# A change to a kernel

A Trainium2 kernel in raw Bass. Each change is traced through the code before it is run; then its result is given, and at the end why.

## The inputs

From the reference program:

~~~python
D_MODEL = 1024
BATCH = 1
SEQ = 1024
DEPTH = 1
CTX_LEN = 256
GRID_W = 64
N_MOD = 9
EPS = 1e-6
D_FF = 2816
ATTN_HEADS = 8
ATTN_KV_HEADS = 2
HEAD_DIM = 64
ROPE_AXIS_DIM = HEAD_DIM // 2
ROPE_THETA = 10000.0
BLOCK_Q = 128
GLA_HEADS = 4
GLA_DK = 64
GLA_DV = 128
GLA_RANK = 16
GLA_GATE_NORM = 16.0
GLA_CHUNK = 64
ATTN_Q_W = ATTN_HEADS * HEAD_DIM
ATTN_KV_W = ATTN_KV_HEADS * HEAD_DIM
GLA_K_W = GLA_HEADS * GLA_DK
GLA_V_W = GLA_HEADS * GLA_DV
N_BRANCH = 2
IN_SIZES = (ATTN_Q_W, ATTN_KV_W, ATTN_KV_W, GLA_K_W, GLA_K_W, GLA_V_W, GLA_V_W, 2 * GLA_RANK, N_BRANCH * D_MODEL)
IN_SPLITS = tuple(int(v) for v in np.cumsum(IN_SIZES)[:-1])
IN_WIDTH = int(sum(IN_SIZES))
kernel_name = "hybrid_gqa_gla_macaron_dit_layer"
_drawn_inputs = setup_inputs
def setup_inputs(seed: int = 0) -> dict:
    key = jax.random.key(seed)
    ks = jax.random.split(key, 19)
    def nrm(k, shape, scale):
        return jax.random.normal(k, shape, jnp.float32) * scale
    D = D_MODEL
    return {
        "x": nrm(ks[0], (BATCH, SEQ, D), 1.0),
        "c": nrm(ks[1], (BATCH, D), 1.0),
        "ctx": nrm(ks[2], (BATCH, CTX_LEN, D), 1.0),
        "c_ctx": nrm(ks[3], (D,), 1.0),
        "w_mod": nrm(ks[4], (DEPTH, D, N_MOD * D), 0.5 * D ** -0.5),
        "b_mod": nrm(ks[5], (DEPTH, N_MOD * D), 0.02),
        "g_norm": 1.0 + nrm(ks[6], (DEPTH, 3, D), 0.02),
        "w_ffn_up": nrm(ks[7], (DEPTH, 2, D, 2 * D_FF), D ** -0.5),
        "w_ffn_down": nrm(ks[8], (DEPTH, 2, D_FF, D), D_FF ** -0.5),
        "w_in": nrm(ks[9], (DEPTH, D, IN_WIDTH), D ** -0.5),
        "g_q": 1.0 + nrm(ks[10], (DEPTH, HEAD_DIM), 0.02),
        "g_k": 1.0 + nrm(ks[11], (DEPTH, HEAD_DIM), 0.02),
        "w_decay": nrm(ks[12], (DEPTH, 2, GLA_RANK, GLA_K_W), GLA_RANK ** -0.5),
        "b_decay": nrm(ks[13], (DEPTH, 2, GLA_K_W), 0.1),
        "g_gla": 1.0 + nrm(ks[14], (DEPTH, GLA_DV), 0.02),
        "w_branch": nrm(ks[15], (DEPTH, N_BRANCH, ATTN_Q_W, D), ATTN_Q_W ** -0.5),
        "b_gate": nrm(ks[16], (DEPTH, N_BRANCH * D), 0.1),
        "w_out": nrm(ks[17], (DEPTH, D, D), D ** -0.5),
        "g_final": 1.0 + nrm(ks[18], (D,), 0.02),
    }
def setup_inputs(seed=0):
    import zlib
    import numpy as np
    out = dict(_drawn_inputs(seed))
    spreads = {}
    factors = {'ctx': 5.422,
     'c_ctx': 4.585,
     'b_mod': 3.422,
     'g_norm': 8.0,
     'g_q': 8.0,
     'g_k': 8.0,
     'w_decay': 2.808,
     'b_decay': 8.0,
     'g_gla': 8.0,
     'b_gate': 8.0,
     'g_final': 2.904}
    for name, (base, spread) in spreads.items():
        noise = np.random.default_rng([zlib.crc32(name.encode()), seed]).standard_normal(out[name].shape)
        drawn = base * np.exp(spread * noise) if base else spread * noise
        out[name] = __import__('jax').numpy.asarray(drawn.astype(out[name].dtype))
    for name, factor in factors.items():
        out[name] = (out[name] * factor).astype(out[name].dtype)
    return out
~~~

## The kernel

This version passes the check below. Parts that the changes do not touch are left out, as marked.

~~~python
from contextlib import ExitStack
import concourse.bass as bass
from concourse import mybir
import numpy as np
F32 = mybir.dt.float32
F32R = mybir.dt.float32r
I32 = mybir.dt.int32
ALU = mybir.AluOpType
ACT = mybir.ActivationFunctionType
AX_X = mybir.AxisListType.X
P = 128
D = 1024
KT = D // P
SEQ = 1024
CTX = 256
TOK = SEQ + CTX
# ... lines 17 to 19 left out
GLA_HEADS, DK, DV = 4, 64, 128
# ... lines 21 to 26 left out
ALL = LAT + [(1024, 256)]
# ... lines 28 to 35 left out
PANEL0 = 2
CHUNK = 128
N_CHUNKS = TOK // CHUNK
LAT_CHUNKS = SEQ // CHUNK
def shape_constants():
    c = np.zeros((P, N_CONST, P), np.float32)
    i = np.arange(P)
    c[i, K_ID, i] = 1
    c[:, K_ONES] = 1
    c[:, K_BLK] = (i[:, None] // HD == i[None, :] // HD)
    c[i, K_PERM, i ^ (HD // 2)] = 1
    for n in range(N_LEVELS):
        half = CHUNK >> (n + 1)
        same = i[:, None] // (2 * half) == i[None, :] // (2 * half)
        other = (i[:, None] // half) != (i[None, :] // half)
        c[:, K_MASK + n] = same & other
    return c.reshape(P, N_CONST * P)
def rope_tables():
    axis = HD // 2
    freqs = np.float32(ROPE_THETA) ** (-np.arange(0, axis, 2, dtype=np.float32) / np.float32(axis))
    t = np.arange(SEQ)
    row, col = (t // GRID_W).astype(np.float32), (t % GRID_W).astype(np.float32)
    ang = np.concatenate([row[:, None] * freqs, col[:, None] * freqs], axis=-1).astype(np.float32)
    d = np.arange(P)
    sign = np.where(d % HD < HD // 2, -1, 1).astype(np.float32)
    cos, sin = np.cos(ang).T, np.sin(ang).T
    return np.stack([cos[d % axis], sin[d % axis] * sign[:, None]]).astype(np.float32)
def build(nc, x, c, ctx_in, c_ctx, w_mod, b_mod, g_norm, w_ffn_up, w_ffn_down, w_in, g_q, g_k,
          w_decay, b_decay, g_gla, w_branch, b_gate, w_out, g_final, consts, rope, out):
    stack = ExitStack()
    base = 16512
    def at(name, kb, shape, dt=F32):
        return nc.alloc_sbuf_tensor_at(name, [P, *shape], dt, offset=base + int(kb * 1024))
    def sem(name):
        return stack.enter_context(nc.semaphore(name))
    h0 = at("h0", 0, [KT, TOK])
# ... lines 72 to 77 stand in the diff
    wh, wl = at("wh", 148, [2, 1024], F32R), at("wl", 156, [2, 1024], F32R)
    silu_a = at("silu_a", 164, [3, 512])
    prod = at("prod", 170, [2, 512])
    sq = at("sq", 174, [2, 512])
    rstd = at("rstd", 178, [TOK])
    cols_a, cols_b = at("cols_a", 183, [P]), at("cols_b", 183.5, [16])
    modv = at("modv", 184, [72, 2])
    coef = at("coef", 184.75, [3, KT, 2])
    gates = at("gates", 185, [3, KT, 2])
    silu_c = at("silu_c", 185.25, [KT, 2])
    cst = at("cst", 185.5, [N_CONST, P])
    vec_a, vec_b = at("vec_a", 193, [P]), at("vec_b", 193.5, [P])
    norm_t = at("norm_t", 193, [2, 512])
    y_rows = at("y_rows", 104, [2, D])
    h1 = at("h1", 40, [KT, SEQ])
    n1h, n1l = at("n1h", 0, [KT, SEQ], F32R), at("n1l", 72, [KT, SEQ], F32R)
    hidh1, hidl1 = at("hidh1", 120, [2, SEQ], F32R), at("hidl1", 128, [2, SEQ], F32R)
    y_fin = at("y_fin", 0, [KT, SEQ])
    eps = cols_b[:, B_ROWS:B_ROWS + 1]
    ident = cst[:, K_ID, :]
    ones = cst[:, K_ONES, :]
    psum = stack.enter_context(nc.psum_tensor("psum", [P, 8 * 512], F32))
    ps = [psum[:, 512 * i:512 * (i + 1)] for i in range(8)]
    raw_loaded = [sem("raw_loaded0"), sem("raw_loaded1")]
    panel_split = sem("panel_split")
    panel_used = sem("panel_used")
    vec_loaded = sem("vec_loaded")
    const_loaded = sem("const_loaded")
    rows_loaded = [sem(f"rows_loaded{i}") for i in range(TOK // P)]
    cols_ready = sem("cols_ready")
    cols_copied = sem("cols_copied")
    turned = sem("turned")
    turn_evac_v, turn_evac_s = sem("turn_evac_v"), sem("turn_evac_s")
    silu_c_done = sem("silu_c_done")
    mod_loaded = [sem(f"mod_loaded{i}") for i in range(3)]
    mod_product = sem("mod_product")
    mod_copied, mod_turned = sem("mod_copied"), sem("mod_turned")
    mod_evac = sem("mod_evac")
    coef_done = sem("coef_done")
    out_stored = [sem("out_stored0"), sem("out_stored1")]
    fin_turned, fin_evac_v, fin_evac_s = sem("fin_turned"), sem("fin_evac_v"), sem("fin_evac_s")
    def split_panel(dve, p, n=1024):
        q, par = p
        dve.wait_ge(raw_loaded[par], 16 * q)
        dve.wait_ge(panel_used, 2 * q + par - 1)
        nc.vector.tensor_copy(wh[:, par, 0:n], raw[:, par, 0:n]).then_inc(panel_split, 1)
        dve.wait_ge(panel_split, 4 * q + 2 * par + 1)
        nc.vector.tensor_tensor(wl[:, par, 0:n], raw[:, par, 0:n], wh[:, par, 0:n].bitcast(F32),
                                ALU.subtract).then_inc(panel_split, 1)
    def pn(p):
        return (p // 2, p % 2)
    def load_panel(sp, p, dst, src):
        q, par = p
        sp.wait_ge(panel_split, 4 * q + 2 * par - 2)
        sp.dma_start(dst, src).then_inc(raw_loaded[par], 16)
    def wait_panel(pe, p):
        q, par = p
        pe.wait_ge(panel_split, 4 * q + 2 * par + 2)
    def three(pe, o, hi_w, lo_w, hi_x, lo_x, first, last):
        pe.matmul(o, hi_w, hi_x, start=first, stop=False)
        pe.matmul(o, hi_w, lo_x, start=False, stop=False)
# ... lines 139 to 144 stand in the diff
            (vec_a[A_BMOD:A_BMOD + 72, :], rows(b_mod[0])),
            (vec_a[A_GNORM:A_GNORM + 24, :], g_norm[0].rearrange("i (r c) -> (i r) c", c=P)),
            (vec_a[A_GFINAL:A_GFINAL + 8, :], rows(g_final)),
            (vec_a[A_BGATE:A_BGATE + 16, :], rows(b_gate[0])),
            (vec_a[A_C:A_C + 8, :], rows(c[0])),
            (vec_b[B_CCTX:B_CCTX + 8, :], rows(c_ctx)),
            (vec_b[B_BDEC:B_BDEC + 4, :], b_decay[0].rearrange("i (r c) -> (i r) c", c=P)),
            (vec_b[B_GGLA:B_GGLA + 1, :], g_gla),
            (vec_b[B_GQ:B_GQ + 1, 0:HD], g_q), (vec_b[B_GQ:B_GQ + 1, HD:P], g_q),
            (vec_b[B_GK:B_GK + 1, 0:HD], g_k), (vec_b[B_GK:B_GK + 1, HD:P], g_k),
        ]
        sp.dma_start(cst[:, :, :], consts.rearrange("p (n c) -> p n c", c=P)).then_inc(const_loaded, 16)
        for dst, src in vec:
            sp.dma_start(dst, src).then_inc(vec_loaded, 16)
# ... lines 159 to 171 stand in the diff
        pe.wait_ge(vec_loaded, 16 * N_VEC_DMA)
        pe.transpose(ps[7][:, 0:P], vec_a[:, :], ident).then_inc(cols_ready, 1)
        pe.transpose(ps[7][:, P:P + B_ROWS], vec_b[0:B_ROWS, :], ident[0:B_ROWS, 0:B_ROWS]).then_inc(cols_ready, 1)
        for i in range(TOK // P):
            pe.wait_ge(rows_loaded[i], 16)
            for q in range(2):
                u = 2 * i + q
                if u >= 6:
                    pe.wait_ge(turn_evac_s if q else turn_evac_v, (u - 6) // 2 + 1)
                for k in range(4):
                    mm = pe.transpose(ps[u % 6][:, k * P:(k + 1) * P],
                                      x_rows[:, i, (4 * q + k) * P:(4 * q + k + 1) * P], ident)
                mm.then_inc(turned, 1)
        pe.wait_ge(silu_c_done, 2)
        pe.wait_ge(cols_copied, 3)
        pe.wait_ge(turn_evac_v, 10)
        pe.wait_ge(turn_evac_s, 10)
    def mod_pe(pe, blocks, to_turn):
        def turn(n):
            pe.wait_ge(mod_copied, n + 1)
            for q in range(4):
                m = 4 * (n % MOD_GROUP) + q
                mm = pe.transpose(ps[3 + n // MOD_GROUP][:, 2 * m:2 * m + 2],
                                  mod_row[0:2, n % 2, q * P:(q + 1) * P], ident[0:2, 0:2])
            mm.then_inc(mod_turned, 1)
        for n in blocks:
            if n >= 2:
                pe.wait_ge(mod_copied, n - 1)
            for half in range(2):
# ... lines 201 to 207 stand in the diff
                turn(n - 2)
        for n in blocks[-2:]:
            if n in to_turn:
                turn(n)
    def mod_copy(dve, n):
        dve.wait_ge(mod_product, 2 * (n + 1))
        if n >= 2:
            dve.wait_ge(mod_turned, n - 1)
        nc.vector.tensor_copy(mod_row[0:2, n % 2, :], ps[6 + n % 2][0:2, :]).then_inc(mod_copied, 1)
    def mod_finish(dve, i):
        dve.wait_ge(mod_turned, MOD_GROUP * (i + 1))
        nc.vector.tensor_tensor(modv[:, 24 * i:24 * i + 24, :],
                                ps[3 + i][:, 0:48].rearrange("p (n s) -> p n s", s=2),
                                cols_a[:, A_BMOD + 24 * i:A_BMOD + 24 * i + 24].unsqueeze(2)
                                .to_broadcast([P, 24, 2]), ALU.add).then_inc(mod_evac, 1)
        dve.wait_ge(mod_evac, i + 1)
        nc.vector.scalar_tensor_tensor(
            coef[:, i, :, :], modv[:, 8 * (3 * i + 1):8 * (3 * i + 2), :], 1.0,
            cols_a[:, A_GNORM + 8 * i:A_GNORM + 8 * i + 8].unsqueeze(2).to_broadcast([P, 8, 2]),
            ALU.add, ALU.mult).then_inc(coef_done, 1)
        nc.vector.tensor_scalar(gates[:, i, :, :], modv[:, 8 * (3 * i + 2):8 * (3 * i + 3), :],
                                1.0 if i == 1 else 0.5, None, ALU.mult).then_inc(coef_done, 1)
    def turn_evac(nc_copy, q, done):
        for i in range(TOK // P):
            u = 2 * i + q
            nc_copy(u, h0[:, 4 * q:4 * q + 4, i * P:(i + 1) * P],
                    ps[u % 6][:, :].rearrange("p (k t) -> p k t", k=4)).then_inc(done, 1)
    def load_act(act):
        act.wait_ge(cols_copied, 3)
        nc.scalar.activation(silu_c[:, :, 0], cols_a[:, A_C:A_C + 8], ACT.Silu).then_inc(silu_c_done, 1)
        nc.scalar.activation(silu_c[:, :, 1], cols_b[:, B_CCTX:B_CCTX + 8], ACT.Silu).then_inc(silu_c_done, 1)
        def copy(u, o, i):
            act.wait_ge(turned, u + 1)
            return nc.scalar.activation(o, i, ACT.Copy)
# ... lines 242 to 286 left out
        def pe(self, pe, before=lambda c: None):
            for c, (t0, w) in enumerate(self.chunks):
                before(c)
                for k in range(KT):
                    u = c * KT + k
                    pe.wait_ge(self.sq_done, self.u0 + u + 1)
                    pe.matmul(ps[c][:, 0:w], ones, sq[:, u % 2, 0:w], start=(k == 0), stop=(k == KT - 1))\
                        .then_inc(self.sq_used, 1)
        def dve(self, dve, after=lambda u: None):
# ... lines 296 to 328 left out
    class Ffn:
# ... lines 330 to 362 left out
        def pe(self, pe):
            C = len(self.chunks)
            def body(g, last):
                for j in range(4):
                    t, half = j // 2, j % 2
                    wait_panel(pe, self.panel(g, j))
                    for c, (t0, w) in enumerate(self.chunks):
                        if j == 0:
                            self.norm.normed(pe, c)
                        pe.wait_ge(self.b_free if half else self.a_free, g * (2 * C) + (t * C + c + 1))
                        if j == 1 and c == 2:
                            pe.wait_ge(self.down_free, g * (8 * C) + self.n_down)
                        o = ps[c + 3 * half][:, 0:w]
                        for k in range(KT):
                            mm = three(pe, o, wh[:, self.slot(j), k * P:(k + 1) * P],
                                       wl[:, self.slot(j), k * P:(k + 1) * P],
                                       self.norm.hi[:, k, t0:t0 + w], self.norm.lo[:, k, t0:t0 + w],
                                       k == 0, k == KT - 1)
                        mm.then_inc(self.up_done if c < C - 1 else panel_used, 1)
                for j in range(4, 6):
                    wait_panel(pe, self.panel(g, j))
                    for n in range(4):
                        for c, (t0, w) in enumerate(self.chunks):
                            i = ((j - 4) * 4 + n) * C + c
                            if j == 4 and n == 0:
                                pe.wait_ge(self.hid_done, g * (4 * C) + 2 * (C + c) + 2)
                            pe.wait_ge(self.down_free, g * (8 * C) + (i + 1))
                            o = ps[self.down_banks[i % self.n_down]][:, 0:w]
                            for k in range(2):
                                cols = slice(k * 512 + n * P, k * 512 + (n + 1) * P)
                                mm = three(pe, o, wh[:, self.slot(j), cols], wl[:, self.slot(j), cols],
                                           self.hh[:, k, t0:t0 + w], self.hl[:, k, t0:t0 + w], k == 0, k == 1)
                            mm.then_inc(self.down_done if not (n == 3 and c == C - 1) else panel_used, 1)
            self.run(pe, body)
        def wait_up(self, eng, g, t, half, c):
            C = len(self.chunks)
            if c < C - 1:
                eng.wait_ge(self.up_done, g * (4 * (C - 1)) + ((2 * t + half) * (C - 1) + c + 1))
            else:
                eng.wait_ge(panel_used, g * 6 + (self.panel0 + 2 * t + half + 1))
# ... lines 403 to 412 left out
        def dve(self, dve):
# ... lines 414 to 442 left out
            def body(g, last):
                for j in range(6):
                    if j < 4:
                        split_panel(dve, self.panel(g, j + 1))
# ... lines 447 to 450 left out
                    if j >= 4:
                        residual(g, j, (0,))
                        if not (last and j == 5):
                            split_panel(dve, self.panel(g, j + 1))
# ... lines 455 to 458 left out
    def result_pe(pe, ready):
        for i in range(SEQ // P):
            ready(pe, i)
            for q in range(2):
# ... lines 463 to 465 left out
                for k in range(4):
                    mm = pe.transpose(ps[2 + u % 6][:, k * P:(k + 1) * P],
                                      y_fin[:, 4 * q + k, i * P:(i + 1) * P], ident)
                mm.then_inc(fin_turned, 1)
# ... lines 470 to 491 left out
    vtok = at("vtok", 80, [N_CHUNKS, GLA_HEADS * DV])
# ... lines 493 to 495 left out
    last = at("last", 152, [4, N_CHUNKS])
    elast = at("elast", 152.5, [4, N_CHUNKS])
# ... lines 498 to 542 left out
    saved = [sem(f"saved{i}") for i in range(4)]
    h_saved = sem("h_saved")
    def win_sp(sp, panel0, ffn0, norm):
        w = w_in[0].rearrange("(k p) n -> p k n", p=P)
        for i, (col, width, _, _) in enumerate(win):
            p = panel0 + i
            load_panel(sp, pn(p), raw[:, p % 2, 0:KT * width].rearrange("p (k n) -> p k n", k=KT),
# ... lines 550 to 553 left out
    def win_pe(pe, panel0, norm):
        u = 0
        for i, (_, m, chunks, _) in enumerate(win):
            p = panel0 + i
            wait_panel(pe, pn(p))
            for c, (t0, w) in enumerate(chunks):
# ... lines 560 to 563 left out
                for k in range(KT):
                    cols = slice(k * m, (k + 1) * m)
                    mm = three(pe, ps[u % 8][0:m, 0:w], wh[:, p % 2, cols], wl[:, p % 2, cols],
                               norm.hi[:, k, t0:t0 + w], norm.lo[:, k, t0:t0 + w], k == 0, k == KT - 1)
                mm.then_inc(win_done if c < len(chunks) - 1 else panel_used, 1)
                u += 1
    def win_act(act, panel0):
        act.wait_ge(h_saved, 16)
        inner, kept = 0, sum(len(ch) for _, _, ch, _ in win[:N_KEPT])
        for u, (i, c) in enumerate(win_units):
            _, m, chunks, target = win[i]
            t0, w = chunks[c]
            if c < len(chunks) - 1:
                inner += 1
                act.wait_ge(win_done, inner)
            else:
                act.wait_ge(panel_used, panel0 + i + 1)
            src = ps[u % 8][0:m, 0:w]
            if i < N_KEPT:
                nc.scalar.activation(target(t0, w), src, ACT.Copy).then_inc(win_evac, 1)
                continue
            n = u - kept
            if n >= 4:
                act.wait_ge(saved[n % 4], 16 * (n // 4))
            if target < 4:
                nc.scalar.activation(staged[:, n % 4, :], src, ACT.Silu).then_inc(win_evac, 1)
            else:
                b = A_BGATE + target - 4
                nc.scalar.activation(staged[:, n % 4, :], src, ACT.Sigmoid, bias=cols_a[:, b:b + 1])\
                    .then_inc(win_evac, 1)
            act.wait_ge(win_evac, u + 1)
            act.dma_start(gate_dram[target, :, t0:t0 + w], staged[:, n % 4, :]).then_inc(saved[n % 4], 16)
    def win_dve(dve, panel0):
        for i, (_, width, _, _) in enumerate(win):
            if i >= 1:
                split_panel(dve, pn(panel0 + i), KT * width)
    dec_loaded = sem("dec_loaded")
    dec_zero = sem("dec_zero")
    g_abs, g_exp, g_ln = sem("g_abs"), sem("g_exp"), sem("g_ln")
    g_logit, g_min, g_la = sem("g_logit"), sem("g_min"), sem("g_la")
    g_scan = sem("g_scan")
    g_last, g_elast, g_diff, g_dexp, g_kk = sem("g_last"), sem("g_elast"), sem("g_diff"), sem("g_dexp"), sem("g_kk")
    g_vt, g_vcopy = sem("g_vt"), sem("g_vcopy")
# ... lines 607 to 615 stand in the diff
        b = [9, 8, 7, 6, 5, 4, 3, 2, 1][s]
        fs = [8, 0, 1, 2, 3, 4, 5, 6, 7]
        bs = [8, 7, 6, 5, 4, 3, 2, 1, 0]
        steps.append((0, f, None if s == 0 else fs[s - 1], fs[s]))
        steps.append((1, b, None if s == 0 else bs[s - 1], bs[s]))
    def gla_state_pe(pe, n_win_units):
        pe.wait_ge(win_evac, n_win_units)
        for ch in range(N_CHUNKS):
            if ch >= 2:
                pe.wait_ge(g_vcopy, ch - 1)
            for j in range(4):
                mm = pe.transpose(ps[4 + ch % 2][:, j * P:(j + 1) * P], gv_f[:, j, ch * P:(ch + 1) * P], ident)
            mm.then_inc(g_vt, 1)
        pe.wait_ge(dec_loaded, 32)
        for u, (j, c) in enumerate(dec_units):
            t0, w = ALL[c]
            if u >= 2:
                pe.wait_ge(g_min, u - 1)
            pe.matmul(ps[u % 2][:, 0:w], wdec[0:2 * RANK, j * P:(j + 1) * P], low_f[0:2 * RANK, t0:t0 + w],
                      start=True, stop=True).then_inc(g_logit, 1)
        def turn_keys(s):
            d, ch, _, _ = steps[s]
            if s >= 2:
                pe.wait_ge(g_kcopy, s - 1)
# ... lines 640 to 647 stand in the diff
                turn_keys(s + 1)
            pe.wait_ge(g_kcopy, s + 1)
            if s >= 2:
                pe.wait_ge(g_state, s - 1)
            for hd in (0, 2, 1, 3):
                r = DK * (hd % 2)
                mm = pe.matmul(ps[2 + 2 * (s % 2) + hd % 2][r:r + DK, (hd // 2) * P:(hd // 2 + 1) * P],
                               ktok[:, s % 2, hd * DK:(hd + 1) * DK], vtok[:, ch, hd * DV:(hd + 1) * DV],
                               start=(hd < 2), stop=True, skip_group_check=True)
            mm.then_inc(g_ds, 1)
    def gla_state_act(act):
        for ch in range(N_CHUNKS):
            act.wait_ge(g_vt, ch + 1)
            nc.scalar.activation(vtok[:, ch, :], ps[4 + ch % 2][:, :], ACT.Copy).then_inc(g_vcopy, 1)
        for u, (j, c) in enumerate(dec_units):
            t0, w = ALL[c]
            b = cols_b[:, B_BDEC + j:B_BDEC + j + 1]
            act.wait_ge(g_logit, u + 1)
            nc.scalar.activation(la[:, j, t0:t0 + w], ps[u % 2][:, 0:w], ACT.Abs, bias=b).then_inc(g_abs, 1)
        for j in range(4):
            act.wait_ge(g_abs, 3 * (j + 1))
            nc.scalar.activation(la[:, j, :], la[:, j, :], ACT.Exp, scale=-1.0).then_inc(g_exp, 1)
        for j in range(4):
            act.wait_ge(g_exp, j + 1)
            nc.scalar.activation(la[:, j, :], la[:, j, :], ACT.Ln, bias=1.0).then_inc(g_ln, 1)
        act.wait_ge(g_last, 4)
        nc.scalar.activation(elast[:, :, :], last[:, :, :], ACT.Exp, scale=1.0 / GATE_NORM).then_inc(g_elast, 1)
        for j in range(4):
            act.wait_ge(g_diff, j + 1)
            nc.scalar.activation(dexp[:, j % 2, :], dexp[:, j % 2, :], ACT.Exp, scale=-1.0 / GATE_NORM)\
                .then_inc(g_dexp, 1)
        for s in range(len(steps)):
            act.wait_ge(g_kt, s + 1)
            if s >= 2:
                act.wait_ge(g_ds, s - 1)
            nc.scalar.activation(ktok[:, s % 2, :], ps[s % 2][:, 0:2 * P], ACT.Copy).then_inc(g_kcopy, 1)
    def gla_state_dve(dve):
        nc.vector.memset(wdec[0:2 * RANK, :], 0.0).then_inc(dec_zero, 1)
        for u, (j, c) in enumerate(dec_units):
            t0, w = ALL[c]
            b = cols_b[:, B_BDEC + j:B_BDEC + j + 1]
            dve.wait_ge(g_abs, u + 1)
            nc.vector.tensor_scalar(cum[:, j, t0:t0 + w], ps[u % 2][:, 0:w], b, 0.0, ALU.add, ALU.min)\
                .then_inc(g_min, 1)
        dve.wait_ge(g_min, len(dec_units))
        for j in range(4):
            dve.wait_ge(g_ln, j + 1)
            nc.vector.tensor_tensor(la[:, j, :], cum[:, j, :], la[:, j, :], ALU.subtract).then_inc(g_la, 1)
            dve.wait_ge(g_la, j + 1)
            for ch in range(N_CHUNKS):
                s = slice(ch * P, (ch + 1) * P)
                if j < 2:
                    o, i = cum[:, j, s], la[:, j, s]
# ... lines 701 to 706 stand in the diff
            nc.vector.tensor_copy(last[:, j, :], v[:, :, P - 1] if j < 2 else v[:, :, 0]).then_inc(g_last, 1)
        dve.wait_ge(g_last, 4)
        def decayed_keys(j):
            dve.wait_ge(g_dexp, j + 1)
            nc.vector.tensor_tensor(kk[:, j, :], dexp[:, j % 2, :], gk_f[:, j % 2, :], ALU.mult).then_inc(g_kk, 1)
        for j in range(4):
            v = cum[:, j, :].rearrange("p (n t) -> p n t", t=P)
            if j >= 2:
                dve.wait_ge(g_kk, j - 1)
            nc.vector.tensor_tensor(dexp[:, j % 2, :].rearrange("p (n t) -> p n t", t=P), v,
                                    last[:, j, :].unsqueeze(2).to_broadcast([P, N_CHUNKS, P]),
                                    ALU.subtract).then_inc(g_diff, 1)
# ... lines 719 to 724 stand in the diff
            if s >= 2:
                dve.wait_ge(g_half, 2 * (s - 1))
            for t in range(2):
                for par in range(2):
                    r = slice(DK * par, DK * par + DK)
                    ds = ps[2 + 2 * (s % 2) + par][r, t * P:(t + 1) * P]
                    done = g_state if (t, par) == (1, 1) else g_half
                    if src is None:
                        nc.vector.tensor_copy(states[r, d, dst, t, :], ds).then_inc(done, 1)
                    else:
                        nc.vector.scalar_tensor_tensor(states[r, d, dst, t, :], states[r, d, src, t, :],
                                                       elast[r, 2 * d + t, ch:ch + 1], ds, ALU.mult, ALU.add)\
                            .then_inc(done, 1)
    g_half = sem("g_half")
    g_lq, g_eq, g_qk, g_sc, g_pred, g_oz, g_oc = (sem("g_lq"), sem("g_eq"), sem("g_qk"), sem("g_sc"), sem("g_pred"),
                                                  sem("g_oz"), sem("g_oc"))
    g_qd, g_qde = sem("g_qd"), sem("g_qde")
    N_SCORES = N_LEVELS + 1
    def bank_of(par, cc):
        return 2 * (cc // 2) + par
    def gla_intra_pe(pe):
        for hf in range(2):
            for lv in range(N_SCORES):
                g = hf * N_SCORES + lv
                pe.wait_ge(g_qk, 2 * g + 2)
                if g >= 2:
                    pe.wait_ge(g_pred, 4 * (g - 1))
                if lv == 1 and hf > 0:
                    pe.wait_ge(g_oc, 4 * hf)
                if g == 0:
                    pe.wait_ge(g_state, len(steps))
                for cc in range(4):
                    for hd in range(GLA_HEADS):
                        r, t, par = slice(DK * (hd % 2), DK * (hd % 2) + DK), hd // 2, hd % 2
# ... lines 759 to 762 left out
                        mm = pe.matmul(ps[4 * (lv % 2) + bank_of(par, cc)][:, col:col + P], w, qcs[lv % 2][r, t, tok],
                                       start=True, stop=True)
                mm.then_inc(g_sc, 1)
# ... lines 766 to 769 left out
            for cc in range(4):
                ch = 4 * hf + cc
                for hd in range(GLA_HEADS):
# ... lines 773 to 776 left out
                    for d in range(2):
                        mm = pe.matmul(o, states[r, d, ch, t, :], qdec[r, d, t, cc * P:(cc + 1) * P],
                                       start=False, stop=(d == 1))
            mm.then_inc(g_oz, 1)
# ... lines 781 to 794 left out
    def gla_intra_dve(dve):
        dve.wait_ge(g_state, len(steps))
        def outputs(hf):
            dve.wait_ge(g_oz, hf + 1)
            for cp in range(2):
                for par in range(2):
                    src = ps[4 + 2 * cp + par][:, :].rearrange("p (c t i) -> p t c i", c=2, t=2)
                    dst = gla_o[:, par::2, hf * 512 + cp * 256:hf * 512 + cp * 256 + 256]\
                        .rearrange("p t (c i) -> p t c i", c=2)
                    nc.vector.tensor_copy(dst, src).then_inc(g_oc, 1)
        for n in range(4):
            dve.wait_ge(saved[n], 16 * 10)
        for hf in range(2):
# ... lines 808 to 840 left out
            def take(lv):
                g = hf * N_SCORES + lv
                dve.wait_ge(g_sc, g + 1)
                for b in range(4):
                    par, cp = b % 2, b // 2
                    dst = scores[:, par, 2 * cp:2 * cp + 2, :, :].rearrange("p c t i -> p (c t) i")
                    src = ps[4 * (lv % 2) + b][:, :].rearrange("p (n i) -> p n i", i=P)
                    if lv == 0:
                        if hf > 0:
                            dve.wait_ge(g_oz, hf)
                        nc.vector.tensor_copy(dst, src).then_inc(g_pred, 1)
                    else:
                        dve.wait_ge(g_pred, 4 * g + b - 3)
                        m = cst[:, K_MASK + lv - 1:K_MASK + lv, :].bitcast(I32).to_broadcast([P, 4, P])
                        nc.vector.copy_predicated(dst, m, src).then_inc(g_pred, 1)
# ... lines 856 to 873 left out
    def gla_out_sp(sp):
        for n in range(4):
            sp.wait_ge(saved[n], 16 * 10)
        sp.wait_ge(g_oz, 2)
        sp.dma_start(gz_s[:, :, :], gate_dram[0:4].rearrange("n p t -> p n t")).then_inc(z_loaded, 16)
    def gla_out_act(act):
# ... lines 880 to 891 left out
        for half in range(2):
            act.wait_ge(o_ln, 4 * half + 4)
            r = gla_r[:, 4 * half:4 * half + 4, :]
# ... lines 895 to 932 left out
    def qk_act(act):
        def square(u):
            src, _, w = qk_src(qk_units[u])
            if u >= 2:
                act.wait_ge(k_ss, u - 1)
            nc.scalar.activation(qk_sq[:, u % 2, 0:w], src, ACT.Square).then_inc(k_sq, 1)
# ... lines 939 to 948 left out
        for u, (kind, t, c) in enumerate(qk_units):
            t0, w = ALL[c]
            act.wait_ge(k_rot, u + 1)
            for half in range(2):
                own = slice(HD * half, HD * half + HD)
                other = slice(HD * (1 - half), HD * (1 - half) + HD)
                r = rot[own, u % 2, 0:w]
                if kind == "q":
                    nc.scalar.activation(qs[own, 2 * t + half, t0:t0 + w], r, ACT.Copy).then_inc(k_hi, 1)
                else:
                    for o in (own, other):
                        nc.scalar.activation(kh[o, half, t0:t0 + w], r, ACT.Copy).then_inc(k_hi, 1)
    def qk_pe(pe):
        pe.wait_ge(o_ln, 8)
        for u, (n0, _, n) in enumerate(qk_blocks):
            pe.wait_ge(k_sq, u + 1)
            for b in range(n):
                mm = pe.matmul(ps[0][:, 2 * (n0 + b):2 * (n0 + b) + 2], qk_sq[:, u % 2, b * P:(b + 1) * P],
                               cst[:, K_BLK, ::HD], start=True, stop=True)
            mm.then_inc(k_ss, 1)
        for n in range(3):
            for b in range(4 if n < 2 else 2):
                kt = 4 * n + b
                mm = pe.transpose(ps[4 + n][:, b * P:(b + 1) * P], v_f[:, kt * P:(kt + 1) * P], ident)
            mm.then_inc(v_turned, 1)
        pe.wait_ge(v_lo, 3)
        def spread(u):
# ... lines 976 to 983 left out
            for b in range(n):
                w = (k_r if kind == "k" else q_r)[:, n0 + b, :]
                mm = pe.matmul(ps[u % 4][:, b * P:(b + 1) * P], w, ident, start=True, stop=True)
            mm.then_inc(k_r_done, 1)
# ... lines 988 to 1000 left out
    def qk_dve(dve):
# ... lines 1002 to 1004 left out
        for n in range(3):
            m = 4 if n < 2 else 2
            src = ps[4 + n][:, 0:m * P].rearrange("p (b g d) -> p b g d", b=m, g=2)
            dve.wait_ge(v_turned, n + 1)
            nc.vector.tensor_copy(vv[:, 4 * n:4 * n + m, :, 0, :], src).then_inc(v_hi, 1)
            dve.wait_ge(v_hi, n + 1)
            nc.vector.tensor_tensor(vv[:, 4 * n:4 * n + m, :, 1, :], src,
                                    vv[:, 4 * n:4 * n + m, :, 0, :].bitcast(F32), ALU.subtract).then_inc(v_lo, 1)
        def low(u):
# ... lines 1014 to 1016 left out
            for half in range(2):
                own = slice(HD * half, HD * half + HD)
                other = slice(HD * (1 - half), HD * (1 - half) + HD)
                r = rot[own, u % 2, 0:w]
                if kind == "q":
                    hd = 2 * t + half
                    nc.vector.tensor_tensor(qs[other, hd, t0:t0 + w], r, qs[own, hd, t0:t0 + w].bitcast(F32),
                                            ALU.subtract).then_inc(k_lo, 1)
                else:
                    for o in (own, other):
                        nc.vector.tensor_tensor(kl[o, half, t0:t0 + w], r, kh[own, half, t0:t0 + w].bitcast(F32),
# ... lines 1028 to 1030 left out
        for u, unit in enumerate(qk_units):
            kind, t, c = unit
            src, t0, w = qk_src(unit)
# ... lines 1034 to 1036 left out
            if c == 2:
                nc.vector.scalar_tensor_tensor(rot[:, u % 2, 0:w], src, g, r, ALU.mult, ALU.mult).then_inc(k_rot, 1)
                low(u - 1)
                continue
            nc.vector.scalar_tensor_tensor(qn[:, m % 2, 0:w], src, g, r, ALU.mult, ALU.mult).then_inc(k_norm, 1)
# ... lines 1042 to 1065 left out
    K_TILES = TOK // P
# ... lines 1067 to 1072 left out
    def att_pe(pe):
        pe.wait_ge(k_lo, N_K_LO)
        pe.wait_ge(v_lo, 3)
        def score(i, context):
# ... lines 1077 to 1082 left out
            for t0, w in ALL[2:] if context else LAT:
# ... lines 1084 to 1086 left out
                mm = pe.matmul(o, q, kl[:, kv, t0:t0 + w], start=False, stop=True)
            mm.then_inc(s_ctx if context else s_lat, 1)
        def turn(i, groups):
            pe.wait_ge(exp_lat, i + 1)
            pe.wait_ge(dg_done, i + 1)
            for r in groups:
# ... lines 1093 to 1096 left out
                for kt in range(a, b):
                    mm = pe.matmul(turned_of(i, r)[:, (kt - a) * P:(kt - a + 1) * P],
                                   probs[i % 3][:, kt * P:(kt + 1) * P], diag[:, i % 2, :], start=True, stop=True)
                mm.then_inc(t_done, 1)
        def values(v, tiles):
# ... lines 1102 to 1106 left out
            for kt in tiles:
                w = vv[:, kt, kv, :, :].rearrange("p a d -> p (a d)")
                pe.matmul(o, w, pth[:, v % 2, kt, :], start=(kt == 0), stop=False)
                mm = pe.matmul(o, w, ptl[:, v % 2, kt, :], start=False, stop=(kt == K_TILES - 1))
            if K_TILES - 1 in tiles:
                mm.then_inc(pv_done, 1)
# ... lines 1113 to 1227 left out
    def merge_sp(sp, panel0):
        wb = w_branch[0].rearrange("b (k p) n -> p (b k) n", p=P)
        sp.wait_ge(a_lo, N_PAIR)
        for n in range(KT):
            load_panel(sp, pn(panel0 + n), raw[:, (panel0 + n) % 2, :].rearrange("p (k n) -> p k n", k=KT),
# ... lines 1233 to 1239 left out
        for n in range(KT):
            load_panel(sp, pn(panel0 + KT + n), raw[:, (panel0 + KT + n) % 2, :].rearrange("p (k n) -> p k n", k=KT),
# ... lines 1242 to 1246 left out
    def merge_pe(pe, panel0):
        pe.wait_ge(a_lo, N_PAIR)
        for n in range(KT):
            p = panel0 + n
            wait_panel(pe, pn(p))
            for b, (hi, lo) in enumerate(((ah, al), (glah, glal))):
                for c, (t0, w) in enumerate(LAT):
# ... lines 1254 to 1256 left out
                    for k in range(4):
                        cols = slice((4 * b + k) * P, (4 * b + k + 1) * P)
                        mm = three(pe, ps[u % 8][:, :], wh[:, p % 2, cols], wl[:, p % 2, cols],
                                   hi[:, k, t0:t0 + w], lo[:, k, t0:t0 + w], k == 0, k == 3)
                    mm.then_inc(m_done if (b, c) != (1, 1) else panel_used, 1)
        pe.wait_ge(m_lo, 16)
        for n in range(KT):
            p = panel0 + KT + n
            wait_panel(pe, pn(p))
            for c, (t0, w) in enumerate(LAT):
# ... lines 1267 to 1269 left out
                for k in range(KT):
                    cols = slice(k * P, (k + 1) * P)
                    mm = three(pe, ps[u % 8][:, :], wh[:, p % 2, cols], wl[:, p % 2, cols],
                               mh[:, k, t0:t0 + w], ml[:, k, t0:t0 + w], k == 0, k == KT - 1)
                mm.then_inc(w_done if c == 0 else panel_used, 1)
    def merge_dve(dve, panel0):
        split_panel(dve, pn(panel0))
        for n in range(KT):
            p = panel0 + n
            split_panel(dve, pn(p + 1))
# ... lines 1280 to 1299 left out
        for n in range(KT):
            p = panel0 + KT + n
            if n + 1 < KT:
                split_panel(dve, pn(p + 1))
# ... lines 1304 to 1313 left out
    norm0 = Norm(0, 0, h0, nh0, nl0, ALL)
    ffn0 = Ffn("f0", 0, 0, h0, norm0, hidh0, hidl0, ALL, PANEL0)
    norm1 = Norm(3, 1, h0, nh0, nl0, ALL)
    win_p0 = ffn0.end_panel
    merge_p0 = win_p0 + len(win)
    norm2 = Norm(6, 2, h1, n1h, n1l, LAT)
    ffn1_p0 = merge_p0 + 2 * KT
# ... lines 1321 to 1323 left out
        return lambda eng, c, k: f(eng) if (c, k) == (0, 0) else None
    block = stack.enter_context(nc.Block())
    @block.sync
    def _(sp):
        load_sp(sp)
        ffn0.sp(sp)
        win_sp(sp, win_p0, ffn0, norm1)
        gla_setup_sp(sp)
        gla_out_sp(sp)
        qk_sp(sp)
        merge_sp(sp, merge_p0)
        ffn1.sp(sp)
        result_sp(sp)
    @block.scalar
    def _(act):
        load_act(act)
        def ready0(act):
            act.wait_ge(turn_evac_v, 10)
            act.wait_ge(turn_evac_s, 10)
            act.wait_ge(coef_done, 2)
        norm0.act(act, once(ready0))
        ffn0.act(act)
        norm1.act(act, once(ffn0.wait_end))
        win_act(act, win_p0)
        gla_state_act(act)
        gla_intra_act(act)
        gla_out_act(act)
        qk_act(act)
        att_act(act)
        norm2.act(act, once(lambda a: a.wait_ge(w_res, 16)))
        ffn1.act(act)
        norm3.act(act, once(ffn1.wait_end))
        result_copy(act, 1, lambda o, i: nc.scalar.activation(o, i, ACT.Copy), fin_evac_s)
    @block.tensor
    def _(pe):
# ... lines 1359 to 1367 stand in the diff
        gla_state_pe(pe, len(win_units))
        gla_intra_pe(pe)
        gla_out_pe(pe)
        qk_pe(pe)
        att_pe(pe)
        merge_pe(pe, merge_p0)
        norm2.pe(pe)
        ffn1.pe(pe)
        norm3.pe(pe)
        result_pe(pe, lambda pe, i: pe.wait_ge(norm3.scaled, norm3.u0 + KT * (1 + i // 4)) if i % 4 == 0 else None)
    @block.vector
    def _(dve):
        dve.sem_inc(panel_split, 2 * PANEL0)
        load_dve(dve)
        dve.wait_ge(turn_evac_s, 10)
# ... lines 1383 to 1396 stand in the diff
        norm1.dve(dve)
        win_dve(dve, win_p0)
        dve.wait_ge(win_evac, len(win_units))
        gla_state_dve(dve)
        gla_intra_dve(dve)
        gla_out_dve(dve)
        qk_dve(dve)
        att_dve(dve)
        merge_dve(dve, merge_p0)
        dve.wait_ge(w_res, 16)
        split_panel(dve, pn(ffn1_p0))
        norm2.dve(dve)
        ffn1.dve(dve)
        ffn1.wait_end(dve)
        norm3.dve(dve)
        result_copy(dve, 0, lambda o, i: nc.vector.tensor_copy(o, i), fin_evac_v)
    stack.close()
_INS = ["x", "c", "ctx", "c_ctx", "w_mod", "b_mod", "g_norm", "w_ffn_up", "w_ffn_down", "w_in", "g_q", "g_k",
        "w_decay", "b_decay", "g_gla", "w_branch", "b_gate", "w_out", "g_final"]
_OUTS = [((1, SEQ, D), "float32")]
def kernel(**inputs):
    import numpy as _np
    import concourse.bacc as _bacc
    from concourse import mybir as _mybir
    from concourse.bass_utils import run_bass_kernel_spmd as _run
    nc = _bacc.Bacc("TRN2", target_bir_lowering=False, num_devices=1)
    arrays, args = {}, []
    given = {name: _np.ascontiguousarray(inputs[name]) for name in _INS}
    given["shape_consts"] = shape_constants()
    given["rope_tables"] = rope_tables()
    for name, a in given.items():
        arrays[f"in_{name}_dram"] = a
        args.append(nc.dram_tensor(f"in_{name}_dram", a.shape, _mybir.dt.from_np(a.dtype), kind="ExternalInput").ap())
    for i, (shape, dtype) in enumerate(_OUTS):
# ... lines 1431 to 1436 left out
~~~

## The check

Each version is built for the chip and then run in the instruction-level simulator with its race detector on. The run must end, and the outputs must be finite and agree with the reference within bounds. A version can fail by a data race, a semaphore race, a deadlock, NaN or inf, wrong values, a read of memory that it has not written, or a refusal by the build. The simulator fills memory that was never written with NaN and refuses most reads of bytes that still belong to an earlier tile.

## Change 1, to the kernel above

~~~diff
--- before.py
+++ after.py
@@ -72,6 +72,8 @@
     nh0, nl0 = at("nh0", 40, [KT, TOK], F32R), at("nl0", 80, [KT, TOK], F32R)
     x_rows = at("x_rows", 40, [TOK // P, D])
     mod_raw = [at("mod_raw0", 120, [4, 512]), at("mod_raw1", 128, [4, 512]), at("mod_raw2", 164, [4, 512])]
+    mod_raw_late = [at("mod_raw_late0", 140, [4, 512]), at("mod_raw_late1", 172, [4, 512]),
+                    at("mod_raw_late2", 164, [4, 512])]
     mod_row = at("mod_row", 201, [2, 512])
     hidh0, hidl0 = at("hidh0", 120, [2, TOK], F32R), at("hidl0", 130, [2, TOK], F32R)
     raw = at("raw", 140, [2, 1024])
@@ -139,6 +141,15 @@
         return pe.matmul(o, lo_w, hi_x, start=False, stop=last)
     MOD_BLOCKS = 9 * D // 512
     MOD_GROUP = MOD_BLOCKS // 3
+    MOD_LATE = 4 * MOD_GROUP
+    def mod_slot(p):
+        return (mod_raw if p < MOD_LATE else mod_raw_late)[p % 3]
+    def mod_load(sp, p):
+        n, half = p // 2, p % 2
+        if p >= 3:
+            sp.wait_ge(mod_product, p - 2)
+        src = w_mod[0].rearrange("(k p) n -> p k n", p=P)[:, 4 * half:4 * half + 4, n * 512:(n + 1) * 512]
+        sp.dma_start(mod_slot(p)[:, :, :], src).then_inc(mod_loaded[p % 3], 16)
     def load_sp(sp):
         rows = lambda a: a.rearrange("(r c) -> r c", c=P)
         vec = [
@@ -159,13 +170,8 @@
         for i in range(TOK // P):
             src = x[0, i * P:(i + 1) * P, :] if i < SEQ // P else ctx_in[0, i * P - SEQ:(i + 1) * P - SEQ, :]
             sp.dma_start(x_rows[:, i, :], src).then_inc(rows_loaded[i], 16)
-        mod_v = w_mod[0].rearrange("(k p) n -> p k n", p=P)
-        for p in range(2 * MOD_BLOCKS):
-            n, half = p // 2, p % 2
-            if p >= 3:
-                sp.wait_ge(mod_product, p - 2)
-            sp.dma_start(mod_raw[p % 3][:, :, :], mod_v[:, 4 * half:4 * half + 4, n * 512:(n + 1) * 512])\
-                .then_inc(mod_loaded[p % 3], 16)
+        for p in range(MOD_LATE):
+            mod_load(sp, p)
     N_VEC_DMA = 12
     def load_pe(pe):
         pe.wait_ge(const_loaded, 16)
@@ -201,7 +207,7 @@
                 p = 2 * n + half
                 pe.wait_ge(mod_loaded[p % 3], 16 * (p // 3 + 1))
                 for k in range(4):
-                    mm = pe.matmul(ps[6 + n % 2][0:2, :], silu_c[:, 4 * half + k, :], mod_raw[p % 3][:, k, :],
+                    mm = pe.matmul(ps[6 + n % 2][0:2, :], silu_c[:, 4 * half + k, :], mod_slot(p)[:, k, :],
                                    start=(p % 2 == 0 and k == 0), stop=(p % 2 == 1 and k == 3))
                 mm.then_inc(mod_product, 1)
             if n - 2 in to_turn:
@@ -607,9 +613,16 @@
     g_kt, g_kcopy, g_ds, g_state = sem("g_kt"), sem("g_kcopy"), sem("g_ds"), sem("g_state")
     dec_units = [(j, c) for j in range(4) for c in range(3)]
     def gla_setup_sp(sp):
+        sp.wait_ge(panel_split, 2 * merge_p0)
+        mod_load(sp, MOD_LATE)
+        mod_load(sp, MOD_LATE + 1)
         sp.wait_ge(dec_zero, 1)
         sp.dma_start(wdec[0:RANK, 0:256], w_decay[0, 0]).then_inc(dec_loaded, 16)
         sp.dma_start(wdec[RANK:2 * RANK, 256:512], w_decay[0, 1]).then_inc(dec_loaded, 16)
+        for n in range(4):
+            sp.wait_ge(saved[n], 16 * 10)
+        for p in range(MOD_LATE + 2, 2 * MOD_BLOCKS):
+            mod_load(sp, p)
     steps = []
     for s in range(9):
         f = [8, 9, 0, 1, 2, 3, 4, 5, 6][s]
@@ -640,8 +653,9 @@
             for t in range(2):
                 mm = pe.transpose(ps[s % 2][:, t * P:(t + 1) * P], kk[:, 2 * d + t, ch * P:(ch + 1) * P], ident)
             mm.then_inc(g_kt, 1)
+        pe.wait_ge(g_vcopy, N_CHUNKS)
+        mod_pe(pe, range(2 * MOD_GROUP, MOD_BLOCKS), range(2 * MOD_GROUP, MOD_BLOCKS))
         pe.wait_ge(g_kk, 4)
-        pe.wait_ge(g_vcopy, N_CHUNKS)
         turn_keys(0)
         for s, (_, ch, _, _) in enumerate(steps):
             if s + 1 < len(steps):
@@ -701,6 +715,7 @@
                 else:
                     o, i = cum[:, j, s][:, ::-1], la[:, j, s][:, ::-1]
                 nc.vector.tensor_tensor_scan(o, ones, i, 0.0, ALU.mult, ALU.add).then_inc(g_scan, 1)
+            mod_copy(dve, 2 * MOD_GROUP + j)
         dve.wait_ge(g_scan, 4 * N_CHUNKS)
         for j in range(4):
             v = cum[:, j, :].rearrange("p (n t) -> p n t", t=P)
@@ -719,6 +734,9 @@
             if j >= 1:
                 decayed_keys(j - 1)
         decayed_keys(3)
+        for n in range(2 * MOD_GROUP + 4, MOD_BLOCKS):
+            mod_copy(dve, n)
+        mod_finish(dve, 2)
         dve.wait_ge(g_elast, 1)
         for s, (d, ch, src, dst) in enumerate(steps):
             dve.wait_ge(g_ds, s + 1)
@@ -1359,9 +1377,8 @@
         pe.sem_inc(panel_used, PANEL0)
         load_pe(pe)
         mod_pe(pe, range(0, MOD_GROUP), range(0, MOD_GROUP))
-        first = range(MOD_GROUP, MOD_GROUP + 4)
-        norm0.pe(pe, lambda c: mod_pe(pe, first, first[:-2]) if c == 2 else None)
-        mod_pe(pe, range(MOD_GROUP + 4, MOD_BLOCKS), range(MOD_GROUP + 2, MOD_BLOCKS))
+        norm0.pe(pe, lambda c: mod_pe(pe, range(MOD_GROUP, MOD_GROUP + 2), ()) if c == 2 else None)
+        mod_pe(pe, range(MOD_GROUP + 2, 2 * MOD_GROUP), range(MOD_GROUP, 2 * MOD_GROUP))
         ffn0.pe(pe)
         norm1.pe(pe)
         win_pe(pe, win_p0, norm1)
@@ -1383,14 +1400,10 @@
         for n in range(MOD_GROUP):
             mod_copy(dve, n)
         mod_finish(dve, 0)
-        due = {3: 6, 5: 7, 8: 8, 9: 9, 11: 10, 14: 11, 17: 12, 20: 13}
+        due = {3: 6, 5: 7, 11: 8, 14: 9, 18: 10, 22: 11}
         norm0.dve(dve, lambda u: mod_copy(dve, due[u]) if u in due else None)
-        for n in range(MOD_GROUP + len(due), MOD_BLOCKS):
-            if n == MOD_BLOCKS - 2:
-                split_panel(dve, pn(PANEL0))
-            mod_copy(dve, n)
+        split_panel(dve, pn(PANEL0))
         mod_finish(dve, 1)
-        mod_finish(dve, 2)
         ffn0.dve(dve)
         ffn0.wait_end(dve)
         split_panel(dve, pn(win_p0))
~~~

### Trace

1. Hunks in order.
 - (a) `mod_raw_late` adds three 8 KiB slots at 140, 172 and 164, which alias `raw`, `prod`/`sq`/`rstd` and `silu_a`.
 - (b) `MOD_LATE = 4 * MOD_GROUP`, `mod_slot` and `mod_load` are new.
 - (c) `load_sp` now loads only p = 0..23.
 - (d) `mod_pe` reads `mod_slot(p)`.
 - (e) `gla_setup_sp` loads p = 24 and 25, then `wdec`, then p = 26..35 after the `saved` waits.
 - (f) `gla_state_pe` runs blocks 12..17 before `pe.wait_ge(g_kk, 4)`, using banks 6 and 7 for products and bank 5 for turns.
 - (g) `gla_state_dve` does `mod_copy` 12..15 in the scan loop, then 16 and 17 and `mod_finish(dve, 2)` after `decayed_keys(3)`.
 - (h) The PE and DVE programs around `norm0` are rescheduled.

2. Constants. `MOD_BLOCKS` = 9*1024/512 = 18, `MOD_GROUP` = 6 and `MOD_LATE` = 24. Block n uses p = 2n and 2n+1, so p = 24 begins block 12. The counts agree.

3. Load counts. p = 24 has slot 0 and waits `mod_product` >= 22. PE waits `mod_loaded[0]` >= 16*9, and p = 0, 3, ..., 24 are nine loads. p = 35 has slot 2 and waits for 33 products; PE wants 16*12. Each slot is reloaded only after its previous panel was consumed, so one semaphore never has two loads in flight. The numbers close.

4. Do the early late-loads overwrite live bytes? `sp.wait_ge(panel_split, 2 * merge_p0)` is reached when every win panel has been split twice, since panel p ends at 2p+2. That frees `raw` at 140-148. The slot at 172-180 covers half of `prod`, all of `sq` and part of `rstd`; norm1 precedes the win splits on DVE, and the win matmuls that consume its result precede the later splits through `panel_used`. The slot at 164 is first written at p = 26, after the four `saved` waits. Placements of `staged`, `dexp`, `kk` and other GLA buffers are left out, so nothing rests on them. `merge_sp` reloads `raw` only later, after `a_lo`.

5. The `norm0` reschedule. Before c == 2, PE runs blocks 6 and 7 with no turns (n-2 = 4 and 5, and `to_turn` is empty). DVE copies 6 and 7 at u = 3 and 5. Block 8 then waits `mod_copied` >= 7, which copy 6 supplies, and `turn(6)` follows. `mod_copy(8)` at u = 11 needs 18 products and `mod_turned` >= 7. PE reaches both after the c = 2 sums; the old schedule also copied a block issued after those sums at u = 11. The last, block 11 at u = 22, needs `mod_turned` >= 10, given by `turn(9)` after block 11. `mod_finish(1)` needs 12 turns, which the closing `blocks[-2:]` loop supplies. No cycle appears in the printed lines.

6. The removed DVE loop held one `split_panel(dve, pn(PANEL0))`; the new code keeps it once, before `mod_finish(1)`. `mod_finish(1)` reads bank 4. FFN writes bank 4 with j = 1, after `wait_panel` for a split issued after `mod_finish(1)` on the same FIFO DVE queue. That read is therefore closed before the overwrite.

7. Can the late blocks deadlock? PE finishes the decay logits and ten `g_vcopy` before block 12. DVE at j = 0 waits 26 products, which p = 24 and 25 give. Block 14 waits `mod_copied` >= 13, then `turn(12)` runs, and `mod_copy(14)` waits `mod_turned` >= 13. Block 17 waits `mod_copied` >= 16, provided by copy 15 at j = 3. Copies 16 and 17 come after `decayed_keys(3)`; that needs only ACT's `g_dexp`, and ACT's Exp and Ln do not wait on these PE blocks. SP's second batch depends on `dec_zero` and `saved`, both earlier. The chain advances.

8. Banks 6 and 7 in this phase: win used `ps[u % 8]`, but PE waits all `win_evac` first. Logits and key turns use banks 0 and 1, value turns 4 and 5, state products 2..5. Intra work starts after `g_state`. The product banks have no rival.

9. Bank 5 is the question: who holds it between the mod turns and `mod_finish(2)`? `turn` writes `ps[3 + n // MOD_GROUP]` = `ps[5]`, columns 0..47, after `pe.wait_ge(g_vcopy, N_CHUNKS)`, so the value copies are over. DVE then reads `ps[3 + i][:, 0:48]` = `ps[5][:, 0:48]` after `mod_turned` >= 18.

10. PE's next writes to bank 5 are in the state loop: `ps[2 + 2 * (s % 2) + hd % 2]`. At s = 1 with hd = 1 this is `ps[5][64:128, 0:128]`. It overlaps the 48 columns in partitions 64..127.

11. What holds PE back at s = 1? After its last turn it waits `g_kk` >= 4; DVE gave those in `decayed_keys(3)`, before copies 16 and 17 and therefore before `mod_finish(2)`. `turn_keys(0)` and `turn_keys(1)` have no state wait. At s = 1, `turn_keys(2)` waits `g_kcopy` >= 1, then PE waits `g_kcopy` >= 2. The guard `if s >= 2: pe.wait_ge(g_state, s - 1)` does not apply.

12. Could ACT carry the order instead? `g_kcopy` for s = 0 and 1 needs only `g_kt`. ACT's earlier waits on DVE are `g_last` and `g_diff`, both raised before `mod_finish(2)`. In the printed code only DVE waits on `mod_evac`, and nothing on PE waits on `coef_done` here. So no semaphore path runs from the DVE read to the s = 1 matmul.

13. Distance in time does not settle it. PE still has two key turns, an ACT round trip and the s = 0 products, so the read probably lands first and values may be right. The Trainium skill's PSUM page says unsynchronised engines on one bank and quadrant collide, and asks for a semaphore guard by bank. At s = 3 the `g_state` wait does order the write after `mod_finish`; only s = 1 is exposed.

14. Weighing. Load slots, counts, the reschedule and the late chain close on printed lines. The unordered pair is DVE's `mod_finish(2)` read of `ps[5]` against PE's s = 1 state matmul. A detector that follows semaphore order should report it on any schedule, while wrong values would need an unlikely delay. The forecast is a data race in PSUM; some doubt remains over how the detector treats accesses far apart in time.

Verdict before the run: it fails with a data race (chance of passing: 21 in 100).

### Result

The version failed with a data race.

~~~text
PsumBankConflict: PSUM bank conflict (core 0): PE WRITE(psum) and the earlier DVE READ(psum) both use PSUM bank 5, partitions 64-95, and nothing orders them: the earlier instruction is DVE instruction #873 and engine PE is only synchronized with DVE instructions through #872.
Prior Instruction I-11823 : DVE TensorTensor wait:S[mod_turned]>=18 out=[dt.float32@modv_71_set+96:[[144, 128], [1, 48]]] in=[dt.float32@psum_set+2560:[[4096, 128], [1, 48]], dt.float32@cols_a_69_set+48:[[128, 128], [1, 24], [0, 2]]] op=AluOpType.add  update:S[mod_evac]++1
Current Instruction I-6097 :  PE Matmult out=[dt.float32@psum_set+264704:[[4096, 64], [1, 128]]] in=[dt.float32@vtok_96_set+4736:[[5120, 128], [1, 128]], dt.float32@ktok_99_set+320:[[512, 128], [1, 64]]] start_tensor_calc=True stop_tensor_calc=True tile_size=(128, 64) tile_position=(0, 64) 
~~~

## Trying a fix

Steps 9 to 12 found it. DVE #873 is `mod_finish(2)` reading at 2560 = 5*512; PE's output offset 264704 = 64*4096 + 2560 is s = 1, hd = 1. PE needs `mod_evac` >= 3, raised by that read, before the state products.

~~~diff
--- before.py
+++ after.py
@@ -657,4 +657,5 @@
         mod_pe(pe, range(2 * MOD_GROUP, MOD_BLOCKS), range(2 * MOD_GROUP, MOD_BLOCKS))
         pe.wait_ge(g_kk, 4)
+        pe.wait_ge(mod_evac, 3)
         turn_keys(0)
         for s, (_, ch, _, _) in enumerate(steps):
~~~

Each `mod_finish` raises `mod_evac` once, so 3 means the read of bank 5 is complete. DVE reaches it from copies 16 and 17 and 18 turns, all issued on PE before the new wait, so no cycle forms. The remaining risk is a second fault that this one hid: left-out GLA buffers may overlap `mod_raw_late`, `mod_row` or `silu_c`, and left-out norm code uses the late coefficients. That keeps some doubt. Chance of passing: 85 in 100.

The patched version passed the check.

The run confirms that the wait on `mod_evac` closes the reported pair and that no second fault showed in the simulator; the patched version was not run on a chip. It cures the fault. It also holds back `turn_keys(0)`, `turn_keys(1)`, the s = 0 products and `turn_keys(2)` until the read of bank 5 in `mod_finish(2)` is complete; a wait just before the s = 1 products would suffice. The forecast's "all issued on PE" is wrong for copies 16 and 17: they are DVE instructions, and PE issues their products and the turns. Its "left-out norm code uses the late coefficients" rests on lines that are not printed.

## Why change 1 failed

The Trainium skill's PSUM page gives the rule that the message applies: guard by bank and quadrant, not by address. Here the two accesses share addresses as well, columns 0 to 47 of partitions 64 to 127, so a read that came after the matmul's write would also take wrong values. In the passing kernel `mod_finish(2)` preceded `ffn0.dve` on DVE, so the later panel splits and key waits ordered it before the state products. A chip would collide only if the accesses overlapped in time, which is unlikely and not run.

The trace in hindsight. The forecast was right, and steps 9 to 12 decided it. Step 13 is false in "PE still has two key turns": there are three, `turn_keys(0)`, `turn_keys(1)` and `turn_keys(2)`, since the s = 1 trip calls `turn_keys(s + 1)` before its matmul. Step 4 is false in "norm1 precedes the win splits on DVE" for the first of them: `split_panel(dve, pn(win_p0))` stands before `norm1.dve(dve)`, and only the later splits, in `win_dve`, follow it; the wait on `panel_split` covers those too, so it still comes after norm1 on DVE. The result settles the open doubt whether the detector objects to accesses far apart in time: it goes by semaphore order. Step 4 left the placements of `staged`, `dexp` and `kk` open because their lines are left out; the patched version keeps those loads and ran through, in the simulator only.

To carry over. When PSUM work is moved next to a loop that reuses its bank, check that some chain of waits runs from the completion of the evacuating read to the first reuse, through the read's own semaphore or through one that is raised in order after it: a guard such as `if s >= 2` gives the first trips no order, and a semaphore raised before the read does not cover it.
